# A change to a kernel

A Trainium2 kernel in raw Bass. Each change is traced through the code before it is run; then its result is given, and at the end why.

## The inputs

From the reference program:

~~~python
D_MODEL = 2048
BATCH = 1
SEQ = 256
DEPTH = 2
CHUNK = 64
MIX_WIDTH = D_MODEL
EPS = 1e-6
HEAD_DIM_A = 64
N_HEADS_A = (MIX_WIDTH // 2) // HEAD_DIM_A
N_KV_A = 4
GROUP_A = N_HEADS_A // N_KV_A
WINDOW = 128
WINDOW_CHUNKS = WINDOW // CHUNK
Q_BLOCK = 128
HIST = WINDOW_CHUNKS * CHUNK
KEY_SPAN = Q_BLOCK + HIST
NUM_BUCKETS = 32
MAX_DISTANCE = 128
LRU_WIDTH = MIX_WIDTH // 2
LRU_BLOCKS = 16
LRU_BLOCK_DIM = LRU_WIDTH // LRU_BLOCKS
CONV_WIDTH = 4
LRU_C = 8.0
HEAD_DIM_C = 128
N_HEADS_C = MIX_WIDTH // HEAD_DIM_C
SB_BLOCK = 128
D_FF = 4 * D_MODEL
Q_COLS = N_HEADS_A * HEAD_DIM_A
KV_COLS = N_KV_A * HEAD_DIM_A
OFF_K = Q_COLS
OFF_V = OFF_K + KV_COLS
OFF_X = OFF_V + KV_COLS
OFF_G = OFF_X + LRU_WIDTH
EVEN_IN = OFF_G + LRU_WIDTH
ODD_IN = 3 * MIX_WIDTH
N_EVEN = (DEPTH + 1) // 2
N_ODD = DEPTH // 2
kernel_name = "chunk_causal_hybrid_swa_rglru_stickbreak"
~~~

The reference program's inputs, by name, type and shape:

~~~text
x: float32 [1, 256, 2048]
rel_bias: float32 [32, 16]
norm_mix: float32 [2, 2048]
even_w_in: float32 [1, 2048, 3584]
even_conv_w: float32 [1, 4, 1024]
even_conv_b: float32 [1, 1024]
even_gate_a_w: float32 [1, 16, 64, 64]
even_gate_a_b: float32 [1, 1024]
even_gate_x_w: float32 [1, 16, 64, 64]
even_gate_x_b: float32 [1, 1024]
even_lru_lambda: float32 [1, 1024]
even_sinks: float32 [1, 16]
even_w_out: float32 [1, 2048, 2048]
odd_w_in: float32 [1, 2048, 6144]
odd_w_out: float32 [1, 2048, 2048]
norm_mlp: float32 [2, 2048]
w_up: float32 [2, 2048, 8192]
w_down: float32 [2, 8192, 2048]
final_norm: float32 [2048]
~~~

## The kernel

This version passes the check below. Parts that the changes do not touch are left out, as marked.

~~~python
# ... lines 1 to 5 stand in the diff
F32 = mybir.dt.float32
F32R = mybir.dt.float32r
BF16 = mybir.dt.bfloat16
ALU = mybir.AluOpType
ACT = mybir.ActivationFunctionType
AX_X = mybir.AxisListType.X
P = 128
# ... lines 13 to 16 left out
KT = 16
GC = 256
SUB_KT = 4
MIX = 12 * 1024 + 520
AHEAD = 3
RAW_SLOTS = 4
SPLIT_SLOTS = 4
# ... lines 24 to 34 left out
def bucket_ranges(rels, num_buckets=32, max_distance=128):
# ... lines 36 to 38 left out
    for at, rel in enumerate(rels):
# ... lines 40 to 47 left out
        else:
            runs.append([b, at, at + 1])
# ... lines 50 to 55 stand in the diff
          even_gate_x_w, even_gate_x_b, even_lru_lambda, even_sinks, even_w_out, odd_w_in, odd_w_out,
          norm_mlp, w_up, w_down, final_norm, out):
    _, S, D = x.shape
    TB = S // P
    NF = D // P
    DFF = w_up.shape[2]
    CHUNKS = DFF // D
# ... lines 63 to 65 left out
    REL = 3 * P
    assert S == 256 and D == 2048 and NF == KT and DFF % D == 0
    w_even_in, w_even_out = even_w_in[0], even_w_out[0]
    w_odd_in, w_odd_out = odd_w_in[0], odd_w_out[0]
    EVEN_IN_COLS = [2 * 512, 0, 512, 3 * 512, 4 * 512, 5 * 512, 6 * 512]
    ODD_IN_COLS = [2 * D + 512 * i for i in range(4)] + [c + 512 * i for i in range(4) for c in (D, 0)]
    Q_EVEN_IN = 0
    Q_EVEN_OUT = Q_EVEN_IN + len(EVEN_IN_COLS)
    Q_MLP0 = Q_EVEN_OUT + 4
    Q_ODD_IN = Q_MLP0 + 8 * CHUNKS
    Q_ODD_OUT = Q_ODD_IN + len(ODD_IN_COLS)
    Q_MLP1 = Q_ODD_OUT + 4
    Q_END = Q_MLP1 + 8 * CHUNKS
    ctx = ExitStack()
    with ctx:
        def sb(name, shape, dt=F32):
            return ctx.enter_context(nc.sbuf_tensor(name, shape, dt))
        def sem(name):
            return ctx.enter_context(nc.semaphore(name))
        raw = sb("raw", [P, RAW_SLOTS, SUB_KT, GC])
        w_split = sb("w_split", [P, SPLIT_SLOTS, 2, SUB_KT, GC], F32R)
        w_hi, w_lo = w_split[:, :, 0], w_split[:, :, 1]
        h = sb("h", [P, TB, D])
        hg_op = sb("hg_op", [P, KT, 2 * S], F32R)
        ff_op = sb("ff_op", [P, KT, 2 * S], F32R)
        cross = sb("cross", [P, 4, S])
# ... lines 92 to 98 stand in the diff
        sq_tok = sb("sq_tok", [P, TB])
        std = sb("std", [P, S + TB])
        rstd_all = sb("rstd", [P, S + TB])
        rstd = rstd_all[:, 0:S]
        rstd_tok = rstd_all[:, S:S + TB]
        ident = sb("ident", [P, P])
# ... lines 105 to 107 left out
        sinks = sb("sinks", [P, HA])
        early_r = sb("early_r", [P, 2048], F32R)
# ... lines 110 to 119 stand in the diff
            v = mix[:, at:at + n]
            names = "abcd"[:len(shape)]
# ... lines 122 to 158 left out
        rel_dram = nc.dram_tensor("rel_dram", [HA, REL], F32, kind="Internal").ap()
# ... lines 160 to 163 left out
        raw_in = [sem(f"raw_in{i}") for i in range(RAW_SLOTS)]
        hi_done = sem("hi_done")
        lo_done = sem("lo_done")
        pe_count = sem("pe_count")
        cross_done = sem("cross_done")
        bank_free = sem("bank_free")
        relu_done = sem("relu_done")
        sq_done = sem("sq_done")
        ff_ready = sem("ff_ready")
        ssq_done = sem("ssq_done")
        sq_done_tok = sem("sq_done_tok")
        tr_pe, tr_hi = sem("tr_pe"), sem("tr_hi")
        g_in, fin_mul = sem("g_in"), sem("fin_mul")
        hg_ready = sem("hg_ready")
# ... lines 178 to 211 left out
        sb_z, sb_sig, sb_left, sb_wq = sem("sb_z"), sem("sb_sig"), sem("sb_left"), sem("sb_wq")
        sb_edge = sem("sb_edge")
# ... lines 214 to 219 stand in the diff
            return isinstance(Q, int) and Q == Q_EVEN_IN
        def after_sub(Q, s, wide):
            if isinstance(s, int) and s < 0:
                return 10 * Q
            if wide:
                return 10 * Q + (s + 1 if s < 7 else 10)
            if by_rows(Q):
                return 10 * Q + s + 1
            return 10 * Q + 5 * (s // 4) + (s % 4 + 1 if s % 4 < 3 else 5)
        def after_half(Q, tb):
            return 10 * Q + 8 + 2 * tb
        def after_tile(Q, i):
            if by_rows(Q):
                return 10 * Q + 7 + max(i, 1)
# ... lines 234 to 242 stand in the diff
        def even_out_count(*stages):
            done = sorted([(k + SWA_OUT, "swa", g) for g, k in enumerate(SWA_FIRST)]
# ... lines 245 to 249 left out
        def rows_512(v):
            return v.rearrange("p (t a) n -> p t (a n)", a=2)
        def load_quad(eng, Q, w, row, col, wide, places=range(8)):
            for s in places:
# ... lines 254 to 256 left out
                if wide or by_rows(Q):
                    src = w[bass.ds(row + s * 2 * P, 2 * P), bass.ds(col, 2 * GC)]
# ... lines 259 to 261 left out
                src = w[bass.ds(row + kq * SUB_KT * P, SUB_KT * P), bass.ds(col + g * GC, GC)]
                eng.dma_start(raw[:, slot], src.rearrange("(t p) n -> p t n", p=P)).then_inc(raw_in[slot], 16)
        def split_hi(act, Q, s, wide=False):
# ... lines 265 to 336 left out
        def act_cross(act, Q, g):
            for i in (2 * g, 2 * g + 1):
                if isinstance(Q, int) and Q in SQUARES_BEFORE:
                    act.wait_ge(sq_done_tok, SQUARES_BEFORE[Q])
                act.wait_ge(pe_count, after_tile(Q, i))
                act.activation(cross[:, i], psum[:, i, S:2 * S], ACT.Copy).then_inc(cross_done, 1)
        def dve_total(dve, Q, W, g):
            for i in (2 * g, 2 * g + 1):
                dve.wait_ge(cross_done, 4 * W + i + 1)
                dve.tensor_tensor(total[:, i], psum[:, i, 0:S], cross[:, i], ALU.add).then_inc(bank_free, 1)
        def turn_pe(pe, nrm, n, Q):
            pe.wait_ge(bank_free, 4 * Q + 4)
            if n >= 2:
                pe.wait_ge(hg_ready, KT * nrm + 4 * (n - 1))
            for pair in range(2):
                turn_pair(pe, 4 + 2 * (n % 2) + pair, 4 * n + 2 * pair)
# ... lines 353 to 370 left out
        def turn_hook(nrm, n, Q):
            first = 0 if n == 3 else 1
            def hook(which, eng, s):
                if which == "pe":
                    if s == first:
                        turn_pe(eng, nrm, n, Q)
                elif which in ("act", "dve") and s == first + 1:
                    for pair in range(2):
                        (turn_act if which == "act" else turn_dve)(eng, nrm, 4 + 2 * (n % 2) + pair, 4 * n + 2 * pair)
            return hook
# ... lines 381 to 385 left out
        def residual(which, eng, Q, n, nrm, scaled=False):
            cols = bass.ds(4 * P * n, 4 * P)
            for tb in range(TB):
                if which == "dve":
                    eng.wait_ge(pe_count, after_half(Q, tb))
                    acc = psum[:, 2 * (n % 2) + tb]
                    if scaled:
                        eng.scalar_tensor_tensor(h[:, tb, cols], acc, rstd_tok[:, tb:tb + 1], h[:, tb, cols],
                                                 ALU.mult, ALU.add).then_inc(bank_free, 2)
                    else:
                        eng.tensor_tensor(h[:, tb, cols], h[:, tb, cols], acc, ALU.add).then_inc(bank_free, 2)
                elif nrm is not None:
                    eng.wait_ge(bank_free, 4 * Q + 2 * tb + 2)
                    if n == 0 and tb == 0:
# ... lines 400 to 421 stand in the diff
            else:
                dve_total(eng, Q, W, g)
        def projected(which, eng, Q, W, g, dst, scale):
            if not by_rows(Q):
                drain(which, eng, Q, W, g)
            if which == "act":
                return
            for i in (2 * g, 2 * g + 1):
                eng.wait_ge(bank_free, 4 * Q + i + 1)
                eng.scalar_tensor_tensor(dst(i), total[:, i], scale, rstd, ALU.mult, ALU.mult).then_inc(proj_done, 1)
# ... lines 432 to 441 left out
        def quad_pe(pe, Q, op, ready, base, after_wide, hook=None):
# ... lines 443 to 449 left out
        def quad_pe_wide(pe, Q, op, ready, base, nth, after_wide, hook=None):
# ... lines 451 to 454 left out
        def quad_pe_last(pe, Q, op, ready, base):
            for s in range(4):
                pe_sub_wide(pe, Q, s, op, ready, base, 3, True)
            for tb in range(TB):
                acc = psum[:, 2 + tb]
                for s in range(4, 8):
                    slot = s % SPLIT_SLOTS
                    pe.wait_ge(lo_done, 8 * Q + s + 1)
                    hi, lo = rows_512(w_hi[:, slot]), rows_512(w_lo[:, slot])
                    for kt in range(2):
                        k = 2 * s + kt
                        xh, xl = op[:, k, tb * P:(tb + 1) * P], op[:, k, S + tb * P:S + (tb + 1) * P]
                        nc.tensor.matmul(acc, xh, hi[:, kt], start=False, stop=False)
# ... lines 468 to 480 stand in the diff
                if hook:
                    hook(which, eng, s)
# ... lines 483 to 491 stand in the diff
                        split_lo(eng, Q, s)
                if s == 7:
                    leave(which, eng)
                if hook:
                    hook(which, eng, s)
        def norm_sum(dve, n):
            dve.wait_ge(sq_done_tok, 8 * (n + 1))
            if n % 2:
                var = std[:, S:S + TB]
                dve.tensor_reduce(sq_tok[:], sq_part[:], AX_X, ALU.add).then_inc(ssq_done, 1)
                dve.wait_ge(ssq_done, n + 1)
                link("dve", dve, dve.tensor_scalar(var, sq_tok[:], 1.0 / D, EPS, ALU.mult, ALU.add))
                dve.reciprocal(rstd_tok, var).then_inc(rstd_done, 1)
                dve.wait_ge(rstd_done, n + 1)
                return
            if n:
                dve.wait_ge(norm_pe, n // 2)
            link("dve", dve, dve.tensor_reduce(sq_tok[:], sq_part[:], AX_X, ALU.add))
            for tb in range(TB):
                ins = dve.tensor_scalar(ssq[:, tb * P:(tb + 1) * P], ident[:], sq_tok[:, tb:tb + 1], None, ALU.mult)
            ins.then_inc(ssq_done, 1)
# ... lines 513 to 530 left out
        def norm_hook(n):
            place = 7 if n == 0 else 3
            def hook(which, eng, s):
                if which == "dve" and s == place - 2:
                    norm_sum(eng, n)
                if s == place - (which == "pe") and n % 2 == 0:
                    norm(which, eng, n)
            return hook
# ... lines 539 to 698 left out
            def hook(which, eng, s):
                for fn, a in stages[which].get(base + 8 * (Q - first_quad) + s, ()):
                    fn(eng, *a)
# ... lines 702 to 1051 left out
        ODD = 1000
# ... lines 1053 to 1066 left out
        def odd_in_leave(Q):
            o = Q - Q_ODD_IN
            def leave(which, eng, g=None):
# ... lines 1070 to 1085 left out
        def both(*hooks):
            def hook(which, eng, s):
# ... lines 1088 to 1101 stand in the diff
                if isinstance(Q, int) and Q == Q_END - 1:
                    quad_pe_last(eng, Q, op, ready, base)
# ... lines 1104 to 1177 stand in the diff
                if v == AT_T1:
                    eng.wait_ge(w_sums, 4 * T + 1)
                else:
# ... lines 1181 to 1256 stand in the diff
                    nc.tensor.matmul(psum[:, bank], xh[:, kt], lo[:, kt], start=False, stop=False, skip_group_check=True)
# ... lines 1258 to 1277 stand in the diff
                    add_product(B, *sum_of_x(3), *ring(v)).then_inc(pe_count, 1)
                elif v == AT_B21:
# ... lines 1280 to 1289 stand in the diff
                        if v == 9 or (v == 15 and tb == 0):
                            ins.then_inc(pe_count, 1)
                    if v != 9:
                        ins.then_inc(pe_count, 3 if v == 15 else 1)
                if v in SUM_AFTER:
                    j = SUM_AFTER[v]
                    pe.wait_ge(w_sum_lo, 3 * T + j + 1)
                    if j < 2:
# ... lines 1298 to 1310 stand in the diff
                if n == 0:
                    hook = both(norm_hook(nrm), hook)
                if n == 0 and nrm:
                    hook = both(turn_hook(nrm, 3, Q0 - 1), hook)
                if n < wide:
                    run_quad_wide(which, eng, Q0 + n, w, 0, col, hg_op, hg_ready, KT * nrm, leave_of(Q0 + n), n, hook)
# ... lines 1317 to 1386 stand in the diff
                pool.wait_ge(bank_free, 4 * (Q_LAST + n) + 4)
                cols = slice(4 * P * n, 4 * P * (n + 1))
                pool.tensor_tensor(y_tok[:, 1, cols], h[:, 1, cols], g_fin[:, cols], ALU.mult).then_inc(fin_mul, 1)
        def end_leave(which, eng):
            for tb in range(TB):
                v, r = std[:, S + tb:S + tb + 1], rstd_tok[:, tb:tb + 1]
                if which == "act":
                    eng.wait_ge(bank_free, 4 * Q_END - 4 + 2 * tb + 2)
# ... lines 1395 to 1494 left out
~~~

## The check

Each version is built for the chip and then run in the instruction-level simulator with its race detector on. The run must end, and the outputs must be finite and agree with the reference within bounds. A version can fail by a data race, a semaphore race, a deadlock, NaN or inf, wrong values, a read of memory that it has not written, or a refusal by the build. The simulator fills memory that was never written with NaN and refuses most reads of bytes that still belong to an earlier tile. The race detector takes semaphore waits and drains, with what follows from them, as order. Queue order serves between TensorE's matmuls and transposes, except in the row-tile case below; on another engine it does not order a compute instruction's write after an earlier compute instruction's read, whatever the distance. It also counts as data races, when nothing orders them, two engines on one PSUM bank and 32-partition quadrant, reads included; two matmuls from different row tiles of one tiling mode into one bank and quadrant; and two Pool instructions in which different Q7 cores both read or both write the same 16 partitions, the cores being counted from each operand's start partition. A wait on an engine's compute instruction covers its earlier compute instructions. Most reads of SBUF or PSUM bytes last written under another tensor's name are refused, padding included.

## Change 1, to the kernel above

~~~diff
--- before.py
+++ after.py
@@ -1,5 +1,6 @@
 import math
 from contextlib import ExitStack
+from dataclasses import dataclass
 import numpy as np
 import concourse.bass as bass
 from concourse import mybir
@@ -50,6 +51,19 @@
     return runs
 def tile(buffer, n, a, b):
     return buffer[:, one(n), a:b].rearrange("p a s -> p (a s)")
+@dataclass
+class Pair:
+    Q: object
+    T: object
+    C: object
+    U: object
+    w: object
+    row: object
+    col: object
+    base: object
+    p: int
+    up: bool
+    after_wide: bool
 def one(n):
     return slice(n, n + 1) if isinstance(n, int) else bass.ds(n, 1)
 def build(nc, x, rel_bias, norm_mix, even_w_in, even_conv_w, even_conv_b, even_gate_a_w, even_gate_a_b,
@@ -92,7 +106,6 @@
         total = sb("total", [P, 4, S])
         relu_sq = sb("relu_sq", [P, 8, S])
         sq_out = cross[:, 0:2].rearrange("p a s -> p (a s)")
-        sq = relu_sq[:, 4:8]
         lg = relu_sq[:, 0:6].rearrange("p (b a) s -> p b (a s)", a=2)
         ssq = sb("ssq", [P, S])
         sq_part = sb("sq_part", [P, TB, 4])
@@ -110,10 +123,14 @@
         smx = sb("smx", [P, 8, 8])
         with nc.sbuf_tensor("mix", [P, MIX], F32) as mix:
             pass
-        x_sum = sb("x_sum", [P, 4, S])
         w_sum = sb("w_sum", [P, 2, 2, 2 * GC])
-        x_sum_op = sb("x_sum_op", [P, 4, 2, S], F32R)
+        ff_sum_op = sb("ff_sum_op", [P, 4, 2, S], F32R)
+        hg_sum_op = sb("hg_sum_op", [P, 4, 2, S], F32R)
         w_sum_op = sb("w_sum_op", [P, 3, 2, 2, 2 * GC], F32R)
+        x_full = w_sum[:, 0].rearrange("p t n -> p (t n)").rearrange("p (i s) -> p i s", i=4)
+        x_sum = relu_sq[:, 4:8]
+        z_first = relu_sq[:, 0:4].rearrange("p (b a) s -> p b (a s)", b=TB)
+        z_second = [b.rearrange("p (b a) s -> p b (a s)", b=TB) for b in (cross, total)]
         psum = ctx.enter_context(nc.psum_tensor("psum", [P, 8, 512], F32))
         def carve(at, shape):
             n = int(np.prod(shape))
@@ -214,6 +231,8 @@
         sb_tr, sb_w, sb_av, sb_hi = sem("sb_tr"), sem("sb_w"), sem("sb_av"), sem("sb_hi")
         y_done, y_act = [sem("y_done0"), sem("y_done1")], sem("y_act")
         x_sums, x_sum_hi, x_sum_lo = sem("x_sums"), sem("x_sum_hi"), sem("x_sum_lo")
+        hg_sums, hg_sum_hi, hg_sum_lo = sem("hg_sums"), sem("hg_sum_hi"), sem("hg_sum_lo")
+        f_tr, f_hi, f_full = sem("f_tr"), sem("f_hi"), sem("f_full")
         w_copy_in, w_sums, w_sum_hi, w_sum_lo = sem("w_copy_in"), sem("w_sums"), sem("w_sum_hi"), sem("w_sum_lo")
         sum_pe, part_added = sem("sum_pe"), sem("part_added")
         def by_rows(Q):
@@ -234,9 +253,8 @@
             return 10 * Q + 5 * (i // 2) + 4 + i % 2
         W_EVEN_IN = 0
         W_MLP0 = W_EVEN_IN + len(EVEN_IN_COLS)
-        W_ODD_IN = W_MLP0 + 4 * CHUNKS
-        W_MLP1 = W_ODD_IN + len(ODD_IN_COLS) - 4
-        SQUARES_BEFORE = {Q_EVEN_IN: 8, Q_MLP0: 16, Q_ODD_IN + 4: 24, Q_MLP1: 32}
+        W_ODD_IN = W_MLP0
+        SQUARES_BEFORE = {Q_EVEN_IN: 8, Q_ODD_IN + 4: 24}
         A_EVEN, A_MLP0 = 0, KT
         A_ODD = A_MLP0 + KT * CHUNKS
         A_MLP1 = A_ODD + KT
@@ -400,22 +418,6 @@
                         eng.wait_ge(ssq_done, nrm)
                         eng.wait_ge(bank_free, 4 * Q)
                     square_act(eng, nrm, n, tb)
-        def hidden(which, eng, Q, W, g, U, n0):
-            if which == "act":
-                act_cross(eng, Q, g)
-                for i in (2 * g, 2 * g + 1):
-                    eng.wait_ge(relu_done, 4 * U + i + 1)
-                    eng.activation(tile(ff_op, n0 + i, 0, S), sq[:, i], ACT.Copy).then_inc(sq_done, 1)
-                return
-            dve_total(eng, Q, W, g)
-            for i in (2 * g, 2 * g + 1):
-                eng.wait_ge(bank_free, 4 * Q + i + 1)
-                eng.scalar_tensor_tensor(sq[:, i], total[:, i], 0.0, total[:, i], ALU.max, ALU.mult).then_inc(relu_done, 1)
-            for i in (2 * g, 2 * g + 1):
-                eng.wait_ge(sq_done, 4 * U + i + 1)
-                eng.tensor_tensor(tile(ff_op, n0 + i, S, 2 * S), sq[:, i],
-                                  tile(ff_op, n0 + i, 0, S).bitcast(F32),
-                                  ALU.subtract).then_inc(ff_ready, 1)
         def drain(which, eng, Q, W, g):
             if which == "act":
                 act_cross(eng, Q, g)
@@ -468,13 +470,10 @@
                         nc.tensor.matmul(acc, xh, lo[:, kt], start=False, stop=False)
                         ins = nc.tensor.matmul(acc, xl, hi[:, kt], start=False, stop=(k == KT - 1))
                 ins.then_inc(pe_count, 4 - 2 * tb)
-        def quad_split(which, eng, Q, leave, hook=None, ahead=None):
+        def quad_split(which, eng, Q, leave, hook=None):
             places = (7, 7) if by_rows(Q) else (4, 7)
             for s in range(8):
-                if ahead and s + AHEAD >= 8:
-                    ahead(which, eng, s + AHEAD - 8)
-                else:
-                    (split_hi if which == "act" else split_lo)(eng, Q, s)
+                (split_hi if which == "act" else split_lo)(eng, Q, s)
                 if by_rows(Q) and s == 7:
                     for g in range(2):
                         drain(which, eng, Q, W_EVEN_IN, g)
@@ -483,9 +482,11 @@
                 for g in range(2):
                     if s == places[g]:
                         leave(which, eng, g)
-        def quad_split_wide(which, eng, Q, leave, hook=None, until=8):
+        def quad_split_wide(which, eng, Q, leave, hook=None, until=8, ahead=None):
             for s in range(8):
-                if s < until:
+                if ahead and s + AHEAD >= 8:
+                    ahead(which, eng, s + AHEAD - 8)
+                elif s < until:
                     if which == "act":
                         split_hi(eng, Q, s, True)
                     else:
@@ -1088,14 +1089,14 @@
                 for f in hooks:
                     f(which, eng, s)
             return hook
-        def run_quad(which, eng, Q, w, row, col, op, ready, base, leave, hook=None, after_wide=False, ahead=None):
+        def run_quad(which, eng, Q, w, row, col, op, ready, base, leave, hook=None, after_wide=False):
             if which == "sp":
                 load_quad(eng, Q, w, row, col, False, range(RAW_SLOTS, 8) if isinstance(Q, int) and Q == 0 else range(8))
             elif which == "pe":
                 quad_pe(eng, Q, op, ready, base, after_wide, hook)
             else:
-                quad_split(which, eng, Q, leave, hook, ahead)
-        def run_quad_wide(which, eng, Q, w, row, col, op, ready, base, leave, nth, hook=None, after_wide=True, until=8):
+                quad_split(which, eng, Q, leave, hook)
+        def run_quad_wide(which, eng, Q, w, row, col, op, ready, base, leave, nth, hook=None, after_wide=True, until=8, ahead=None):
             if which == "sp":
                 load_quad(eng, Q, w, row, col, True)
             elif which == "pe":
@@ -1104,74 +1105,98 @@
                 else:
                     quad_pe_wide(eng, Q, op, ready, base, nth, after_wide, hook)
             else:
-                quad_split_wide(which, eng, Q, leave, hook, until)
+                quad_split_wide(which, eng, Q, leave, hook, until, ahead)
         PAIR = [(1, 0), (0, 0), (0, 2), (0, 3), (1, 1), (0, 4), (0, 5), (0, 1), (0, 6), (0, 7)] + [(1, s) for s in range(2, 8)]
         AT_T1, AT_B11, AT_B22, AT_B21 = 0, 1, 4, 7
         SUM_AFTER = {5: 0, 7: 1, 8: 2}
         SUM_AT = (0, 1, 0)
+        A0 = (A_MLP0, A_MLP1)
+        T0 = (0, 4 * (CHUNKS - 1) + 2)
+        def up_pair(layer, c, p):
+            Q0 = (Q_MLP0, Q_MLP1)[layer]
+            return Pair(Q0 + 8 * c + 2 * p, T0[layer] + 4 * c + p, (CHUNKS - 1) * layer + c, 2 * CHUNKS * layer + 2 * c + p, w_up[layer],
+                        0, D * c + 1024 * p, KT * (2 * layer + 1), p, True, isinstance(c, int) and c + p == 0)
+        def down_pair(layer, c, p):
+            Q0 = (Q_MLP0, Q_MLP1)[layer]
+            return Pair(Q0 + 8 * c + 4 + 2 * p, T0[layer] + 4 * c + 2 + p, (CHUNKS - 1) * layer + c, None, w_down[layer],
+                        D * c, 1024 * p, A0[layer] + KT * c, p, False, False)
         def after_pair(Q, v):
             return 10 * Q + (v + 1 if v < 9 else 11 if v == 9 else v + 2 if v < 15 else 20)
         def after_pair_half(Q, n, tb):
             return 10 * Q + (10 + tb if n == 0 else 17 + 3 * tb)
         def pair_banks(p):
             return 1 + 2 * p, 2 * p, 2 - 2 * p, 3 - 2 * p
-        def load_pair(sp, Q, w, row, col, T):
+        def load_pair(sp, d):
+            Q, T = d.Q, d.T
             for v, (n, s) in enumerate(PAIR):
                 slot = v % RAW_SLOTS
-                if v not in (AT_B11, AT_B21):
-                    sp.wait_ge(lo_done, 8 * Q + (v + 1 if v + 1 in (AT_B11, AT_B21) else v) - RAW_SLOTS + 1)
-                src = w[bass.ds(row + s * 2 * P, 2 * P), bass.ds(col + n * 2 * GC, 2 * GC)].rearrange("(t p) n -> p t n", p=P)
+                sp.wait_ge(lo_done, 8 * Q + (AT_B22 + 1 if v == AT_B22 + RAW_SLOTS else v - RAW_SLOTS) + 1)
+                src = d.w[bass.ds(d.row + s * 2 * P, 2 * P), bass.ds(d.col + n * 2 * GC, 2 * GC)].rearrange("(t p) n -> p t n", p=P)
                 sp.dma_start(rows_512(raw[:, slot]), src).then_inc(raw_in[slot], 16)
                 if v == AT_B11:
-                    src = w[bass.ds(row, 2 * P), bass.ds(col + 2 * GC, 2 * GC)].rearrange("(t p) n -> p t n", p=P)
-                    if not (isinstance(T, int) and T == 0):
+                    src = d.w[bass.ds(d.row, 2 * P), bass.ds(d.col + 2 * GC, 2 * GC)].rearrange("(t p) n -> p t n", p=P)
+                    if T:
                         sp.wait_ge(w_sum_lo, 3 * T - 1)
                     sp.dma_start(w_sum[:, 1], src).then_inc(w_copy_in, 16)
-        def x_sums_dve(dve, C, U):
-            dve.wait_ge(relu_done, 4 * U + 4)
-            a11, a21 = sq[:, 0:2, 0:P], sq[:, 0:2, P:S]
-            a12, a22 = sq[:, 2:4, 0:P], sq[:, 2:4, P:S]
+        def sums_of_x(dve, first, second, signal, count):
+            a11, a21 = first[:, :, 0:P], first[:, :, P:S]
+            a12, a22 = second[:, :, 0:P], second[:, :, P:S]
             s1, s2, s3, s4 = (x_sum[:, i].rearrange("p (t n) -> p t n", t=2) for i in range(4))
-            dve.tensor_tensor(s1, a21, a22, ALU.add).then_inc(x_sums, 1)
-            dve.tensor_tensor(s3, a11, a21, ALU.subtract).then_inc(x_sums, 1)
-            dve.wait_ge(x_sums, 4 * C + 1)
-            dve.tensor_tensor(s2, s1, a11, ALU.subtract).then_inc(x_sums, 1)
-            dve.wait_ge(x_sums, 4 * C + 3)
-            dve.tensor_tensor(s4, a12, s2, ALU.subtract).then_inc(x_sums, 1)
-        def x_sums_split(which, eng, C):
+            dve.tensor_tensor(s1, a21, a22, ALU.add).then_inc(signal, 1)
+            dve.tensor_tensor(s3, a11, a21, ALU.subtract).then_inc(signal, 1)
+            dve.wait_ge(signal, count + 1)
+            dve.tensor_tensor(s2, s1, a11, ALU.subtract).then_inc(signal, 1)
+            dve.wait_ge(signal, count + 3)
+            dve.tensor_tensor(s4, a12, s2, ALU.subtract).then_inc(signal, 1)
+        def hg_sums_dve(dve, layer, nrm):
+            dve.wait_ge(hg_ready, KT * nrm + 4)
+            dve.tensor_tensor(x_full, hg_op[:, 0:4, 0:S].bitcast(F32), hg_op[:, 0:4, S:2 * S].bitcast(F32), ALU.add).then_inc(hg_sums, 1)
+            dve.wait_ge(hg_sums, 5 * layer + 1)
+            sums_of_x(dve, x_full[:, 0:2], x_full[:, 2:4], hg_sums, 5 * layer + 1)
+        def hg_sums_split(which, eng, layer):
             if which == "act":
-                eng.wait_ge(x_sums, 4 * C + 4)
-                if not (isinstance(C, int) and C == 0):
-                    eng.wait_ge(sum_pe, 6 * C)
-                eng.activation(x_sum_op[:, :, 0], x_sum[:], ACT.Copy).then_inc(x_sum_hi, 1)
+                eng.wait_ge(hg_sums, 5 * layer + 5)
+                eng.activation(hg_sum_op[:, :, 0], x_sum, ACT.Copy).then_inc(hg_sum_hi, 1)
             else:
-                eng.wait_ge(x_sum_hi, C + 1)
-                eng.tensor_tensor(x_sum_op[:, :, 1], x_sum[:], x_sum_op[:, :, 0].bitcast(F32), ALU.subtract).then_inc(x_sum_lo, 1)
-        def w_sum_t1(dve, Q, T):
+                eng.wait_ge(hg_sum_hi, layer + 1)
+                eng.tensor_tensor(hg_sum_op[:, :, 1], x_sum, hg_sum_op[:, :, 0].bitcast(F32), ALU.subtract).then_inc(hg_sum_lo, 1)
+        def ff_sums_dve(dve, C):
+            dve.wait_ge(f_full, 2 * C + 2)
+            sums_of_x(dve, total[:, 0:2], total[:, 2:4], x_sums, 4 * C)
+        def ff_sums_split(which, eng, d):
+            if which == "act":
+                eng.wait_ge(x_sums, 4 * d.C + 4)
+                eng.wait_ge(sum_pe, 3 * d.T)
+                eng.activation(ff_sum_op[:, :, 0], x_sum, ACT.Copy).then_inc(x_sum_hi, 1)
+            else:
+                eng.wait_ge(x_sum_hi, d.C + 1)
+                eng.tensor_tensor(ff_sum_op[:, :, 1], x_sum, ff_sum_op[:, :, 0].bitcast(F32), ALU.subtract).then_inc(x_sum_lo, 1)
+        def w_sum_t1(dve, Q):
             dve.wait_ge(raw_in[0], 16 * (2 * Q + 1))
             dve.wait_ge(raw_in[1], 16 * (2 * Q + 1))
             dve.tensor_tensor(w_sum[:, 0], rows_512(raw[:, 0]), rows_512(raw[:, 1]), ALU.subtract).then_inc(w_sums, 1)
-        def w_sum_t3_t2(dve, Q, T):
+        def w_sum_t2_t3(dve, Q, T):
             dve.wait_ge(raw_in[0], 16 * (2 * Q + 2))
+            dve.wait_ge(w_sums, 4 * T + 1)
+            dve.tensor_tensor(w_sum[:, 0], rows_512(raw[:, 0]), w_sum[:, 0], ALU.subtract).then_inc(w_sums, 1)
             dve.wait_ge(w_copy_in, 16 * (T + 1))
             dve.tensor_tensor(w_sum[:, 1], rows_512(raw[:, 0]), w_sum[:, 1], ALU.subtract).then_inc(w_sums, 1)
-            dve.wait_ge(w_sums, 4 * T + 1)
-            dve.tensor_tensor(w_sum[:, 0], rows_512(raw[:, 0]), w_sum[:, 0], ALU.subtract).then_inc(w_sums, 1)
         def w_sum_t4(dve, Q, T):
             dve.wait_ge(raw_in[3], 16 * (2 * Q + 2))
-            dve.wait_ge(w_sums, 4 * T + 3)
+            dve.wait_ge(w_sums, 4 * T + 2)
             dve.tensor_tensor(w_sum[:, 0], rows_512(raw[:, 3]), w_sum[:, 0], ALU.subtract).then_inc(w_sums, 1)
         def w_sum_split(which, eng, T, j):
             src = w_sum[:, SUM_AT[j]]
             if which == "act":
-                eng.wait_ge(w_sums, 4 * T + (3, 2, 4)[j])
+                eng.wait_ge(w_sums, 4 * T + 2 + j)
                 if not (isinstance(T, int) and T == 0):
                     eng.wait_ge(sum_pe, 3 * T + j - 2)
                 eng.activation(w_sum_op[:, j, 0], src, ACT.Copy).then_inc(w_sum_hi, 1)
             else:
                 eng.wait_ge(w_sum_hi, 3 * T + j + 1)
                 eng.tensor_tensor(w_sum_op[:, j, 1], src, w_sum_op[:, j, 0].bitcast(F32), ALU.subtract).then_inc(w_sum_lo, 1)
-        def pair_split(which, eng, Q, T, p, v):
+        def pair_split(which, eng, d, v):
+            Q, T = d.Q, d.T
             slot = v % SPLIT_SLOTS
             src = w_sum[:, 0] if v == AT_T1 else rows_512(raw[:, slot])
             if which == "act":
@@ -1181,76 +1206,172 @@
                     eng.wait_ge(raw_in[slot], 16 * (2 * Q + v // RAW_SLOTS + 1))
                 if v >= SPLIT_SLOTS:
                     eng.wait_ge(pe_count, after_pair(Q, v - SPLIT_SLOTS))
-                elif p:
+                elif d.after_wide:
+                    eng.wait_ge(pe_count, after_sub(Q - 1, 8 + v - SPLIT_SLOTS, True))
+                else:
                     eng.wait_ge(pe_count, after_pair(Q - 2, 16 + v - SPLIT_SLOTS))
-                else:
-                    eng.wait_ge(pe_count, after_sub(Q - 1, 8 + v - SPLIT_SLOTS, False))
                 eng.activation(rows_512(w_hi[:, slot]), src, ACT.Copy).then_inc(hi_done, 1)
             else:
                 if v == AT_T1:
-                    w_sum_t1(eng, Q, T)
+                    w_sum_t1(eng, Q)
                 eng.wait_ge(hi_done, 8 * Q + v + 1)
                 eng.tensor_tensor(rows_512(w_lo[:, slot]), src, rows_512(w_hi[:, slot]).bitcast(F32),
                                   ALU.subtract).then_inc(lo_done, 1)
-        def pair_next_split(which, eng, Q, v):
-            if which == "act":
-                eng.wait_ge(raw_in[v], 16 * (2 * Q + 5))
-                eng.wait_ge(pe_count, after_pair(Q, 12 + v))
-                eng.activation(w_hi[:, v], raw[:, v], ACT.Copy).then_inc(hi_done, 1)
-            else:
-                eng.wait_ge(hi_done, 8 * Q + 17 + v)
-                eng.tensor_tensor(w_lo[:, v], raw[:, v], w_hi[:, v].bitcast(F32), ALU.subtract).then_inc(lo_done, 1)
+        def split_after_pair(d):
+            def ahead(which, eng, v):
+                if which == "act":
+                    eng.wait_ge(raw_in[v], 16 * (2 * d.Q + 5))
+                    eng.wait_ge(pe_count, after_pair(d.Q, 12 + v))
+                    eng.activation(w_hi[:, v], raw[:, v], ACT.Copy).then_inc(hi_done, 1)
+                else:
+                    eng.wait_ge(hi_done, 8 * d.Q + 17 + v)
+                    eng.tensor_tensor(w_lo[:, v], raw[:, v], w_hi[:, v].bitcast(F32), ALU.subtract).then_inc(lo_done, 1)
+            return ahead
+        def pair_ahead(d):
+            return lambda which, eng, v: pair_split(which, eng, d, v)
         def pair_add(dve, tb, n, bank, signal, count):
             cols = slice(4 * P * n, 4 * P * (n + 1))
             dve.scalar_tensor_tensor(h[:, tb, cols], psum[:, bank], rstd_tok[:, tb:tb + 1], h[:, tb, cols],
                                      ALU.mult, ALU.add).then_inc(signal, count)
-        def pair_dve(dve, Q, T, p, ahead):
-            A, B, C, D = pair_banks(p)
-            n0, n1 = 2 * p, 2 * p + 1
+        def z_of(d, n):
+            return z_second[d.p] if n else z_first
+        def f_act(act, d, n):
+            z = z_of(d, n)
+            act.wait_ge(bank_free, 4 * d.Q + 4 * n + 4)
+            act.activation(z, z, ACT.Relu).then_inc(relu_done, 1)
+            act.wait_ge(relu_done, 2 * d.U + n + 1)
+            act.activation(z, z, ACT.Square).then_inc(sq_done, 1)
+        def f_turn_pe(pe, d, layer, c, n, sums=False):
+            z = z_of(d, n)
+            pe.wait_ge(sq_done, 2 * d.U + n + 1)
+            pe.wait_ge(ff_ready, A0[layer] + KT * c + 8 * d.p + 4 * n - 4)
+            if d.after_wide:
+                pe.wait_ge(hg_ready, d.base + KT)
+            if n == 0 and d.p == 1 and sums:
+                pe.wait_ge(x_sums, 4 * d.C + 4)
+            for k in range(4):
+                for tb in range(TB):
+                    ins = nc.tensor.transpose(psum[:, 4 + 2 * n + k // 2, (k % 2) * S + tb * P:(k % 2) * S + (tb + 1) * P],
+                                              z[:, tb, k * P:(k + 1) * P], ident[:])
+                if k % 2:
+                    ins.then_inc(f_tr, 1)
+        def f_split(which, eng, d, layer, c, n, full=False):
+            for b in range(2):
+                src = psum[:, 4 + 2 * n + b].rearrange("p (t n) -> p t n", t=2)
+                k = 8 * d.p + 4 * n + 2 * b
+                if which == "act":
+                    eng.wait_ge(f_tr, 4 * d.U + 2 * n + b + 1)
+                    eng.activation(ff_op[:, k:k + 2, 0:S], src, ACT.Copy).then_inc(f_hi, 1)
+                    if full:
+                        eng.activation(total[:, 2 * b:2 * b + 2], src, ACT.Copy).then_inc(f_full, 1)
+                else:
+                    eng.wait_ge(f_hi, 4 * d.U + 2 * n + b + 1)
+                    eng.tensor_tensor(ff_op[:, k:k + 2, S:2 * S], src, ff_op[:, k:k + 2, 0:S].bitcast(F32),
+                                      ALU.subtract).then_inc(ff_ready, 2)
+        def second_hook(d, layer, c, turn_at, split_at):
+            def hook(which, eng, s):
+                if which == "act" and s == 0:
+                    f_act(eng, d, 1)
+                if which == "pe" and s == turn_at:
+                    f_turn_pe(eng, d, layer, c, 1)
+                if which in ("act", "dve") and s == split_at:
+                    f_split(which, eng, d, layer, c, 1)
+            return hook
+        def first_hook(d, layer, c, sums, full):
+            def hook(which, eng, s):
+                if which == "act" and s == 11:
+                    f_act(eng, d, 0)
+                if which == "pe" and s == 12:
+                    f_turn_pe(eng, d, layer, c, 0, sums)
+                if which in ("act", "dve") and s == 13:
+                    f_split(which, eng, d, layer, c, 0, full)
+                if which == "dve" and s == 14 and full:
+                    ff_sums_dve(eng, d.C)
+            return hook
+        def pair_dve(dve, d, ahead, hook):
+            Q, T = d.Q, d.T
+            A, B, C, D = pair_banks(d.p)
+            n0, n1 = 2 * d.p, 2 * d.p + 1
             for s in range(16):
-                if s == 1:
-                    dve.wait_ge(pe_count, after_pair(Q, AT_T1))
-                    pair_add(dve, 1, n1, B, part_added, 1)
-                    w_sum_t3_t2(dve, Q, T)
                 if s == 4:
                     w_sum_t4(dve, Q, T)
                 if s < 16 - AHEAD:
-                    pair_split("dve", dve, Q, T, p, s + AHEAD)
+                    pair_split("dve", dve, d, s + AHEAD)
                 else:
                     ahead("dve", dve, s + AHEAD - 16)
+                if s == 1:
+                    if not d.up:
+                        dve.wait_ge(pe_count, after_pair(Q, AT_T1))
+                        pair_add(dve, 1, n1, B, part_added, 1)
+                    w_sum_t2_t3(dve, Q, T)
                 if s == 2:
-                    dve.wait_ge(pe_count, after_pair(Q, AT_B11))
-                    pair_add(dve, 0, n0, A, part_added, 1)
+                    if not d.up:
+                        dve.wait_ge(pe_count, after_pair(Q, AT_B11))
+                        pair_add(dve, 0, n0, A, part_added, 1)
                     w_sum_split("dve", dve, T, 0)
                 if s == 3:
                     w_sum_split("dve", dve, T, 1)
                 if s == 5:
-                    dve.wait_ge(sum_pe, 3 * T + 1)
-                    pair_add(dve, 0, n1, A, part_added, 1)
+                    if not d.up:
+                        dve.wait_ge(sum_pe, 3 * T + 1)
+                        pair_add(dve, 0, n1, A, part_added, 1)
                     w_sum_split("dve", dve, T, 2)
-                if s == 7:
+                if s == 7 and not d.up:
                     dve.wait_ge(sum_pe, 3 * T + 2)
                     pair_add(dve, 1, n0, A, part_added, 1)
                 if s == 10:
                     dve.wait_ge(part_added, 4 * T + 4)
                     for tb, bank in enumerate((C, D)):
                         dve.wait_ge(pe_count, after_pair_half(Q, 0, tb))
-                        pair_add(dve, tb, n0, bank, bank_free, 2)
+                        if d.up:
+                            dve.tensor_tensor(z_first[:, tb], psum[:, bank], z_first[:, tb], ALU.add).then_inc(bank_free, 2)
+                        else:
+                            pair_add(dve, tb, n0, bank, bank_free, 2)
+                if hook:
+                    hook("dve", dve, s)
             for tb, bank in enumerate((B, A)):
                 dve.wait_ge(pe_count, after_pair_half(Q, 1, tb))
-                pair_add(dve, tb, n1, bank, bank_free, 2)
-        def pair_act(act, Q, T, p, ahead):
+                if d.up:
+                    z = z_second[d.p]
+                    dve.tensor_tensor(z[:, tb], psum[:, bank], z[:, tb], ALU.add).then_inc(bank_free, 2)
+                else:
+                    pair_add(dve, tb, n1, bank, bank_free, 2)
+        def part_copy(act, d, n, tb, bank):
+            act.activation(z_of(d, n)[:, tb], psum[:, bank], ACT.Copy).then_inc(part_added, 1)
+        def pair_act(act, d, ahead, hook, sums):
+            Q, T = d.Q, d.T
+            A, B, C, D = pair_banks(d.p)
             for s in range(16):
                 if s < 16 - AHEAD:
-                    pair_split("act", act, Q, T, p, s + AHEAD)
+                    pair_split("act", act, d, s + AHEAD)
                 else:
                     ahead("act", act, s + AHEAD - 16)
+                if d.up:
+                    if s == 1:
+                        if d.after_wide:
+                            act.wait_ge(sq_done_tok, d.base // KT * 8 + 8)
+                        if d.p == 1 and sums:
+                            act.wait_ge(x_sums, 4 * d.C + 4)
+                        act.wait_ge(pe_count, after_pair(Q, AT_T1))
+                        part_copy(act, d, 1, 1, B)
+                    if s == 2:
+                        act.wait_ge(pe_count, after_pair(Q, AT_B11))
+                        part_copy(act, d, 0, 0, A)
+                    if s == 5:
+                        act.wait_ge(sum_pe, 3 * T + 1)
+                        part_copy(act, d, 1, 0, A)
+                    if s == 7:
+                        act.wait_ge(sum_pe, 3 * T + 2)
+                        part_copy(act, d, 0, 1, A)
                 for j, place in enumerate((2, 3, 5)):
                     if s == place:
                         w_sum_split("act", act, T, j)
-        def pair_pe(pe, Q, T, C0, base, p):
-            A, B, C, D = pair_banks(p)
-            LOW, HIGH = slice(0, P), slice(P, S)
+                if hook:
+                    hook("act", act, s)
+        def pair_pe(pe, d, hook):
+            Q, T = d.Q, d.T
+            A, B, C, D = pair_banks(d.p)
+            op, ready, sum_op = (hg_op, hg_ready, hg_sum_op) if d.up else (ff_op, ff_ready, ff_sum_op)
             def add_product(bank, xh, xl, hi, lo, first=False):
                 for kt in range(2):
                     nc.tensor.matmul(psum[:, bank], xh[:, kt], hi[:, kt], start=first and kt == 0, stop=False, skip_group_check=True)
@@ -1258,20 +1379,23 @@
                     ins = nc.tensor.matmul(psum[:, bank], xl[:, kt], hi[:, kt], start=False, stop=kt == 1, skip_group_check=True)
                 return ins
             def x(k, tb):
-                return ff_op[:, k:k + 2, tb * P:(tb + 1) * P], ff_op[:, k:k + 2, S + tb * P:S + (tb + 1) * P]
+                return op[:, k:k + 2, tb * P:(tb + 1) * P], op[:, k:k + 2, S + tb * P:S + (tb + 1) * P]
             def sum_of_x(i):
-                return tuple(x_sum_op[:, i, part].rearrange("p (t n) -> p t n", t=2) for part in range(2))
+                return tuple(sum_op[:, i, part].rearrange("p (t n) -> p t n", t=2) for part in range(2))
             def ring(v):
                 return rows_512(w_hi[:, v % SPLIT_SLOTS]), rows_512(w_lo[:, v % SPLIT_SLOTS])
             for v, (n, s) in enumerate(PAIR):
                 pe.wait_ge(lo_done, 8 * Q + v + 1)
                 if v == AT_T1:
-                    pe.wait_ge(x_sum_lo, C0 + 1)
-                    pe.wait_ge(bank_free, 4 * Q - 4 + 1 if p == 0 else 4 * Q - 6)
+                    if d.up:
+                        pe.wait_ge(hg_sum_lo, (d.base // KT + 1) // 2)
+                    else:
+                        pe.wait_ge(x_sum_lo, d.C + 1)
+                    pe.wait_ge(bank_free, 4 * Q - 6)
                     add_product(B, *sum_of_x(0), *ring(v), True).then_inc(pe_count, 1)
                 elif v == AT_B11:
-                    pe.wait_ge(ff_ready, base + 4)
-                    pe.wait_ge(bank_free, 4 * Q - 4 + 2 if p == 0 else 4 * Q - 4)
+                    pe.wait_ge(ready, d.base + 4)
+                    pe.wait_ge(bank_free, 4 * Q - 4)
                     add_product(A, *x(0, 0), *ring(v), True).then_inc(pe_count, 1)
                 elif v == AT_B22:
                     pe.wait_ge(part_added, 4 * T + 1)
@@ -1280,10 +1404,10 @@
                     add_product(C, *x(2, 0), *ring(v)).then_inc(pe_count, 1)
                 else:
                     if n == 0:
-                        pe.wait_ge(ff_ready, base + 2 * (s + 1))
+                        pe.wait_ge(ready, d.base + 2 * (s + 1))
                     for tb, bank in enumerate((C, D) if n == 0 else (B, A)):
                         if v == 2:
-                            pe.wait_ge(bank_free, 4 * Q - 1 + tb if p == 0 else 4 * Q - 2 + 2 * tb)
+                            pe.wait_ge(bank_free, 4 * Q - 2 + 2 * tb)
                         if v == 10 and tb == 1:
                             pe.wait_ge(part_added, 4 * T + 4)
                         ins = add_product(bank, *x(2 * s, tb), *ring(v), v == 2)
@@ -1298,13 +1422,17 @@
                         pe.wait_ge(part_added, 4 * T + 2 + j)
                     operand = sum_of_x(1 + j) if j < 2 else x(2, 1)
                     add_product(A if j < 2 else D, *operand, w_sum_op[:, j, 0], w_sum_op[:, j, 1]).then_inc(sum_pe, 1)
-        def run_pair(which, eng, Q, w, row, col, T, C0, base, p, ahead):
+                if hook:
+                    hook("pe", pe, v)
+        def run_pair(which, eng, d, ahead, hook=None, sums=False):
             if which == "sp":
-                load_pair(eng, Q, w, row, col, T)
+                load_pair(eng, d)
             elif which == "pe":
-                pair_pe(eng, Q, T, C0, base, p)
+                pair_pe(eng, d, hook)
+            elif which == "act":
+                pair_act(eng, d, ahead, hook, sums)
             else:
-                (pair_act if which == "act" else pair_dve)(eng, Q, T, p, ahead)
+                pair_dve(eng, d, ahead, hook)
         def mixer_in(which, eng, w, Q0, cols, leave_of, nrm, key0, wide):
             for n, col in enumerate(cols):
                 hook = stage_hook(Q0, key0, Q0 + n)
@@ -1317,70 +1445,88 @@
                 else:
                     run_quad(which, eng, Q0 + n, w, 0, col, hg_op, hg_ready, KT * nrm, leave_of(Q0 + n), hook,
                              wide > 0 and n == wide)
-        def mixer_out(which, eng, w, Q0, base, nrm, first_quad, key0):
+        def mixer_out(which, eng, w, Q0, base, nrm, first_quad, key0, layer):
+            def sums_hook(which, eng, s):
+                if which == "dve" and s == 2:
+                    hg_sums_dve(eng, layer, nrm)
+                if which in ("act", "dve") and s == 4:
+                    hg_sums_split(which, eng, layer)
             for n in range(4):
                 hook = stage_hook(first_quad, key0, Q0 + n)
                 if n:
                     hook = both(hook, turn_hook(nrm, n - 1, Q0 + n - 1))
+                if n == 2:
+                    hook = both(hook, sums_hook)
                 def leave(which, eng, n=n):
                     residual(which, eng, Q0 + n, n, nrm)
-                run_quad_wide(which, eng, Q0 + n, w, 0, 512 * n, ff_op, ff_ready, base, leave, n, hook, n > 0)
-        def mlp(which, eng, layer, Q0, W0, A0, nrm):
-            wu, wd = w_up[layer], w_down[layer]
-            U0 = 4 * CHUNKS * layer
+                run_quad_wide(which, eng, Q0 + n, w, 0, 512 * n, ff_op, ff_ready, base, leave, n, hook, n > 0,
+                              ahead=pair_ahead(up_pair(layer, 0, 0)) if n == 3 else None)
+        def mlp(which, eng, layer, Q0, A0, nrm):
+            wd = w_down[layer]
             last_layer = nrm + 1 == LAST_NORM
-            def up(c, g, hook=None, after_wide=False, ahead=None, sums=False):
-                Q = Q0 + 8 * c + g
-                def leave(which, eng, grp):
-                    hidden(which, eng, Q, W0 + 4 * c + g, grp, U0 + 4 * c + g, 4 * g)
-                    if sums and which == "dve" and grp == 1:
-                        x_sums_dve(eng, C0 + c, U0 + 4 * c + g)
-                run_quad(which, eng, Q, wu, 0, D * c + 512 * g, hg_op, hg_ready, KT * nrm, leave, hook, after_wide, ahead)
             def down(c, n, prep=None, hook=None, until=8):
                 Q = Q0 + 8 * c + 4 + n
                 run_quad_wide(which, eng, Q, wd, D * c, 512 * n, ff_op, ff_ready, A0 + KT * c,
-                              (lambda which, eng: residual(which, eng, Q, n, prep, True)) if until == 8 else end_leave, n, hook, n > 0, until)
-            def chunk_by_sums(c, hook):
-                def pair_split_of(p):
-                    return lambda which, eng, v: pair_split(which, eng, Q0 + 8 * c + 4 + 2 * p, 2 * (C0 + c) + p, p, v)
-                def sums_hook(which, eng, s):
-                    if s == 1 and which in ("act", "dve"):
-                        x_sums_split(which, eng, C0 + c)
-                up(c, 0, hook, True, sums=True)
-                with eng.Fori(1, 3) as g:
-                    up(c, g)
-                up(c, 3, sums_hook, ahead=pair_split_of(0))
-                Q = Q0 + 8 * c + 4
-                for p in range(2):
-                    ahead = (lambda which, eng, v: pair_next_split(which, eng, Q + 2, v)) if p else pair_split_of(1)
-                    run_pair(which, eng, Q + 2 * p, wd, D * c, 1024 * p, 2 * (C0 + c) + p, C0 + c, A0 + KT * c, p, ahead)
-            C0 = (CHUNKS - 1) * layer
-            chunk_by_sums(0, both(norm_hook(nrm), turn_hook(nrm, 3, Q0 - 1)))
-            with eng.Fori(1, CHUNKS - 1) as c:
-                chunk_by_sums(c, None)
+                              (lambda which, eng: residual(which, eng, Q, n, prep, True)) if until == 8 else end_leave, n, hook, True, until)
+            def start_hook(which, eng, s):
+                if which == "dve" and s == 6:
+                    norm_sum(eng, nrm)
+                if which == "pe" and s == 2:
+                    turn_pe(eng, nrm, 3, Q0 - 1)
+                if which in ("act", "dve") and s == 3:
+                    for pair in range(2):
+                        (turn_act if which == "act" else turn_dve)(eng, nrm, 6 + pair, 12 + 2 * pair)
+            def ff_split_hook(d):
+                def hook(which, eng, s):
+                    if which in ("act", "dve") and s == 4:
+                        ff_sums_split(which, eng, d)
+                return hook
+            def chunk(c, sums):
+                up0, up1 = up_pair(layer, c, 0), up_pair(layer, c, 1)
+                hooks = [first_hook(up0, layer, c, False, sums)]
+                if isinstance(c, int) and c == 0:
+                    hooks.append(start_hook)
+                run_pair(which, eng, up0, pair_ahead(up1), both(*hooks))
+                hooks = [second_hook(up0, layer, c, 2, 2), first_hook(up1, layer, c, sums, False)]
+                if sums:
+                    hooks.append(ff_split_hook(up1))
+                down0, down1 = down_pair(layer, c, 0), down_pair(layer, c, 1)
+                run_pair(which, eng, up1, pair_ahead(down0) if sums else split_after_pair(up1), both(*hooks), sums)
+                if sums:
+                    run_pair(which, eng, down0, pair_ahead(down1), second_hook(up1, layer, c, 2, 2))
+                    run_pair(which, eng, down1, pair_ahead(up_pair(layer, c + 1, 0)))
+            chunk(0, True)
+            if which == "sp":
+                for c in range(1, CHUNKS - 1):
+                    chunk(c, True)
+            else:
+                with eng.Fori(1, CHUNKS - 1) as c:
+                    chunk(c, True)
             c = CHUNKS - 1
-            up(c, 0, None, True)
-            with eng.Fori(1, 4) as g:
-                up(c, g)
+            chunk(c, False)
             for n in range(4):
+                hook = second_hook(up_pair(layer, c, 1), layer, c, 1, 2) if n == 0 else None
                 if last_layer:
-                    down(c, n, nrm + 1, end_hook, 8 - AHEAD if n == 3 else 8)
+                    hook = both(hook, end_hook) if hook else end_hook
+                    down(c, n, nrm + 1, hook, 8 - AHEAD if n == 3 else 8)
                 else:
-                    down(c, n, nrm + 1, turn_hook(nrm + 1, n - 1, Q0 + 8 * c + 4 + n - 1) if n else None)
+                    if n:
+                        hook = turn_hook(nrm + 1, n - 1, Q0 + 8 * c + 4 + n - 1)
+                    down(c, n, nrm + 1, hook)
         def program(which, eng):
             mixer_in(which, eng, w_even_in, Q_EVEN_IN, EVEN_IN_COLS, even_in_leave, 0, 0, 0)
-            mixer_out(which, eng, w_even_out, Q_EVEN_OUT, A_EVEN, 1, Q_EVEN_IN, 0)
-            mlp(which, eng, 0, Q_MLP0, W_MLP0, A_MLP0, 1)
+            mixer_out(which, eng, w_even_out, Q_EVEN_OUT, A_EVEN, 1, Q_EVEN_IN, 0, 0)
+            mlp(which, eng, 0, Q_MLP0, A_MLP0, 1)
             mixer_in(which, eng, w_odd_in, Q_ODD_IN, ODD_IN_COLS, odd_in_leave, 2, ODD, 4)
-            mixer_out(which, eng, w_odd_out, Q_ODD_OUT, A_ODD, 3, Q_ODD_IN, ODD)
-            mlp(which, eng, 1, Q_MLP1, W_MLP1, A_MLP1, 3)
+            mixer_out(which, eng, w_odd_out, Q_ODD_OUT, A_ODD, 3, Q_ODD_IN, ODD, 1)
+            mlp(which, eng, 1, Q_MLP1, A_MLP1, 3)
         Q_LAST = Q_END - 4
         LAST_COLS = slice(3 * 512, D)
         def end_hook(which, eng, s):
             if which == "act" and s == 0:
                 eng.preload_act_table(ACT.Sqrt)
         def gain_pool(pool):
-            pool.wait_ge(ff_ready, A_MLP1 + KT * (CHUNKS - 1) + 1)
+            pool.wait_ge(ff_ready, A_MLP1 + KT * CHUNKS)
             pool.dma_start(g_fin, final_norm.partition_broadcast(P)).then_inc(g_in, 16)
             pool.wait_ge(g_in, 16)
             for n in range(3):
~~~

### Trace

1. The diff, hunk by hunk.
 - `Pair` dataclass: descriptor fields only.
 - `sq` is gone. `x_sum` becomes `relu_sq[:, 4:8]`, `z_first` is `relu_sq[:, 0:4]`, `z_second` is `cross` and `total`, and `x_full` is `w_sum[:, 0]`. `x_sum_op` is replaced by `ff_sum_op` and `hg_sum_op`.
 - New semaphores `hg_sums`, `hg_sum_hi`, `hg_sum_lo`, `f_tr`, `f_hi`, `f_full`. W counts and `SQUARES_BEFORE` shrink.
 - `hidden` is removed; `ahead` moves from `quad_split` to `quad_split_wide`.
 - `up_pair` and `down_pair` are new; `load_pair`, the x sums and the w sums are rewritten.
 - The up projection now uses pairs: `part_copy`, `f_act`, `f_turn_pe` (PSUM banks 4 to 7), `f_split`, and hooks.
 - `pair_pe` picks `hg_op` or `ff_op`. `mixer_out`, `mlp` and the `gain_pool` wait change.

2. Space. The tensors after `mix` sit in the bytes that the `with ... pass` released. `mix` is (12288+520)*4 = 51232 bytes. The new set is `w_sum` 8192, `ff_sum_op` 8192, `hg_sum_op` 8192 and `w_sum_op` 24576, 49152 in all, which stays inside `mix`.

3. Indices, with `CHUNKS` = 8192/2048 = 4. T in layer 0 runs 0 to 11 for chunks 0 to 2, then 12 and 13 for the last chunk's up pairs. `T0[1]` = 4*3+2 = 14 continues it. U runs 0 to 7, then from 8. C is 0 to 2, then from 3; the last chunk's C is used by no sums. Each pair adds 16 to `hi_done` and `lo_done`, which matches two quads. Counts agree.

4. Bank waits in `pair_pe`. For p=0: A=1, B=0, C=2, D=3. The pair before (p=1) frees bank 0 at 4Q-6, bank 1 at 4Q-4, bank 2 at 4Q-2 and bank 3 at 4Q. The waits `4 * Q - 6`, `4 * Q - 4` and `4 * Q - 2 + 2 * tb` name those. For chunk 0 after two wide quads, quad Q-2 frees banks 0 and 1 at the same counts. This holds.

5. Raw slots in `load_pair`. Load v=4 waits for `lo_done` 8Q+1; the split of v=0 follows t1, which read raw 0 and 1. Load v=8 waits for 8Q+6, the split of v=5 at DVE s=2, issued after t2 and t3 at s=1, and a wait covers earlier instructions of that engine. Load v=11 waits for 8Q+8, issued after t4. No slot is overwritten early.

6. Does `w_sum_t4` write `w_sum[:, 0]` too early? ACT's j=0 read is covered by the DVE wait on `w_sum_hi`. DVE's own j=0 read at s=2 comes before the t4 write at s=4, and the waits between (`hi_done` 8Q+7, `w_sum_hi` 3T+2, `raw_in[3]`, `w_sums` 4T+2, and those of the hooks) do not visibly depend on `w_sum_lo` 3T+1. This stays open, but that pair of instructions also stood in the version that passes, so it is weak evidence.

7. Partial sums. ACT copies B to z of n1 tb 1, A to n0 tb 0, A to n1 tb 0 and A to n0 tb 1, the same four targets that `pair_add` has for the down pairs. DVE adds at s=10 after `part_added` 4T+4. PE waits for 4T+1 before B continues, and for 4T+2 and 4T+3 before A continues. Values and order agree.

8. Reuse of `cross`: `act.wait_ge(sq_done_tok, d.base // KT * 8 + 8)` orders the squares written through `sq_out` before the first copy. Reuse of `total`: the up1 copies wait for `x_sums` 4C+4, so the sums have read it. `x_full` is read out before t1, because `hg_sum_hi` waits for `hg_sums` 5*layer+5 and DVE then waits for `hg_sum_hi`.

9. Deadlock at the hooks of up0: DVE s=10 needs `pe_count` 10Q+11, from v=9. ACT s=11 needs `bank_free` 4Q+4 from that. PE after v=12 needs `sq_done` from ACT. ACT's work up to s=11 needs PE only to v=10. No cycle appears here.

10. `f_turn_pe`, banks 4 and 5 for n=0, 6 and 7 for n=1. For p=0, n=0 the `ff_ready` wait is the previous chunk's 12, its up1 n=0. For p=1, n=0 it is 4, up0 n=0. These cover DVE's reads. The second ACT read of up0 n=0 is covered for the next PE write by `pe.wait_ge(x_sums, 4 * d.C + 4)`, since `ff_sums_dve` waited for `f_full`.

11. Within `f_split` itself, with `full` true (up0 of chunks 0, 1 and 2, n=0). ACT issues for b=0:
 `eng.activation(ff_op[:, k:k + 2, 0:S], src, ACT.Copy).then_inc(f_hi, 1)` and then
 `eng.activation(total[:, 2 * b:2 * b + 2], src, ACT.Copy).then_inc(f_full, 1)`.
 Both read bank 4, all 128 partitions. DVE for b=0 does `eng.wait_ge(f_hi, 4 * d.U + 2 * n + b + 1)`, for U=0 the value 1, and then `tensor_tensor` reads the same `src`, bank 4. Is DVE's read ordered with the second ACT read?

12. `f_hi` reaches 1 when the first activation completes, before the `f_full` one is done; it says nothing about that later instruction. DVE's only wait on `f_full` is in `ff_sums_dve` at s=14, after the subtraction at s=13. In the other direction, ACT waits on neither `ff_ready` nor anything else DVE posts between its two activations. So ScalarE's second read and VectorE's read of bank 4, quadrants 0 to 3, are unordered. The same holds for b=1 on bank 5, where DVE waits for 2.

13. The Trainium skill's PSUM page states that ScalarE and VectorE reading one bank and quadrant at once raise a collision, reads against reads included, with wrong data read. The check counts this as a data race.

14. Could an earlier event hide it? It is reached in chunk 0 of layer 0. Steps 3 to 9 found no stop on the way there. `gain_pool` now waits for `A_MLP1 + KT * CHUNKS`, all 16 per chunk, after the last pair's matmuls, so its load is later than the sum operands' use.

15. Weighing: the unordered bank 4 and bank 5 reads in `f_split` lack an ordering wait in both directions and occur at the first chunk; step 6 would be the same class. The forecast is a data race reported as a PSUM bank conflict between the `f_full` activation and DVE's low-part subtraction.

Verdict before the run: it fails with a data race (chance of passing: 5 in 100).

### Result

The version failed with a data race.

~~~text
PsumBankConflict: PSUM bank conflict (core 0): DVE READ(psum) and the earlier Activation READ(psum) both use PSUM bank 4, partitions 0-31, and nothing orders them: the earlier instruction is Activation instruction #306 and engine DVE is only synchronized with Activation instructions through #305.
Prior Instruction I-2406 : ACT Activation out=[dt.float32@total_set:[[1024, 128], [1, 512]]] in=[dt.float32@psum_set+2048:[[4096, 128], [1, 512]], 0, 1, 0] func=ActivationFunctionType.Copy  update:S[f_full]++1
Current Instruction I-6129 : DVE TensorTensor out=[dt.float32r@ff_op_set+256:[[8192, 128], [512, 2], [1, 256]]] in=[dt.float32@psum_set+2048:[[4096, 128], [1, 512]], dt.float32@ff_op_set:[[8192, 128], [512, 2], [1, 256]]] op=AluOpType.subtract  update:S[ff_ready]+=2
~~~

## Trying a fix

Steps 11 and 12 found this. Activation #305 posts `f_hi`, #306 (I-2406) posts `f_full`; DVE's subtraction I-6129 is synchronized only through #305, yet both read bank 4. Posting `f_hi` from the later ACT read cures both banks without a new wait.

~~~diff
--- before.py
+++ after.py
@@ -1262,7 +1262,7 @@
                 if which == "act":
                     eng.wait_ge(f_tr, 4 * d.U + 2 * n + b + 1)
-                    eng.activation(ff_op[:, k:k + 2, 0:S], src, ACT.Copy).then_inc(f_hi, 1)
                     if full:
                         eng.activation(total[:, 2 * b:2 * b + 2], src, ACT.Copy).then_inc(f_full, 1)
+                    eng.activation(ff_op[:, k:k + 2, 0:S], src, ACT.Copy).then_inc(f_hi, 1)
                 else:
                     eng.wait_ge(f_hi, 4 * d.U + 2 * n + b + 1)
~~~

The `f_full` copy now precedes the activation that posts `f_hi`, so DVE's existing wait covers both reads of bank 4, and likewise of bank 5. No count or space total changes, and `total` is still written after `f_tr`. The risk is a second fault that this early stop hid: the open question of step 6, the early use of `w_sum` and `hg_sum_op` over `mix`, or a wait in the last chunk. Chance of passing: 80 in 100.

The patched version passed the check.

The run confirms the cure: `f_hi` now follows both ACT reads of a bank, so DVE's unchanged wait covers banks 4 and 5; no chip run was made. `f_full` stays posted and awaited by `ff_sums_dve`. What is given up is only that ACT writes `ff_op` after the `total` copy, so the subtraction starts after both; reads of one bank could not overlap anyway. The forecast's hidden second fault did not appear.

## Why change 1 failed

The deciding rule is that two engines may not access one bank and quadrant at once, reads included; it comes from the Trainium skill's PSUM page and the check. By that page, overlapping reads on a chip raise `PSUM_COLLISION` and mostly return wrong data.

Before the change, `act_cross` read each tile of the up projection once and posted `cross_done` from that read, and `dve_total` waited for it.

The trace in hindsight. The forecast was right. Steps 11 and 12 decided it and hold, with step 13 supplying the read-against-read rule.

Step 6 left open the write of `w_sum[:, 0]` after DVE's own read of it. The patched version leaves those lines alone and passes, so the check raises no objection; the printed lines still do not show what orders them. In step 14, the remark on the `gain_pool` load rests partly on where `g_fin` lies, which is left out.

To carry over. When one engine gains a second read of a PSUM bank and quadrant that another engine also reads, check that something orders the second read too, before or after the other engine's read. A wait that covers only the first read is not enough.
